# A change to a kernel

A Trainium2 kernel in raw Bass. Each change is traced through the code before it is run; then its result is given, and at the end why.

## The inputs

From the reference program:

~~~python
D_MODEL = 1024
BATCH = 1
SEQ = 2048
DEPTH = 1
POOL_WINDOWS = (2, 4, 8, 16)
POOL_GROUP = D_MODEL // 16
D_A = POOL_GROUP * len(POOL_WINDOWS)
N_HEADS = 8
HEAD_DIM = 64
D_B = N_HEADS * HEAD_DIM
Q_BLOCK = 128
SSM_GROUP = 16
D_C = D_MODEL // 4
SSM_GROUPS = D_C // SSM_GROUP
SSM_STATE = 64
DT_MIN = 0.001
DT_MAX = 0.1
DEEPNORM_ALPHA = (2.0 * DEPTH) ** 0.25
DEEPNORM_BETA = (8.0 * DEPTH) ** -0.25
LN_EPS = 1e-5
N_BRANCHES = 3
IN_SIZES = (D_A, D_A,
            D_B, D_B, D_B,
            N_HEADS,
            D_B,
            D_C, D_C,
            N_BRANCHES * D_MODEL)
IN_SPLITS = tuple(int(v) for v in np.cumsum(IN_SIZES)[:-1])
D_IN = int(sum(IN_SIZES))
F_OFFSET = D_A * 2 + D_B * 3
kernel_name = "hybrid_pool_fox_s5_gated_deepnorm"
~~~

The reference program's inputs, by name, type and shape:

~~~text
x: float32 [1, 2048, 1024]
w_in: float32 [1, 1024, 6152]
b_in: float32 [1, 6152]
pool_w: float32 [1, 4, 64, 64]
pool_scale: float32 [1, 256]
ssm_a_re: float32 [1, 16, 64]
ssm_a_im: float32 [1, 16, 64]
ssm_log_dt: float32 [1, 16]
ssm_b_re: float32 [1, 16, 64, 16]
ssm_b_im: float32 [1, 16, 64, 16]
ssm_c_re: float32 [1, 16, 16, 64]
ssm_c_im: float32 [1, 16, 16, 64]
ssm_d: float32 [1, 256]
w_glu: float32 [1, 256, 256]
b_glu: float32 [1, 256]
w_up_a: float32 [1, 256, 1024]
w_up_b: float32 [1, 512, 1024]
w_up_c: float32 [1, 256, 1024]
w_out: float32 [1, 1024, 1024]
ln_g: float32 [1, 1024]
ln_b: float32 [1, 1024]
~~~

## The kernel

This version passes the check below. Parts that the changes do not touch are left out, as marked.

~~~python
from contextlib import ExitStack
import numpy as np
import concourse.bass as bass
from concourse import mybir
F32 = mybir.dt.float32
F32R = mybir.dt.float32r
BF16 = mybir.dt.bfloat16
ACT = mybir.ActivationFunctionType
ALU = mybir.AluOpType
AX_X = mybir.AxisListType.X
P = 128
D = 1024
S = 2048
KT = D // P
HALF = S // 2
BANK = 512
NCH = HALF // BANK
WINDOWS = (2, 4, 8, 16)
HEADS = 8
HD = 64
D_B = HEADS * HD
D_C = D // 4
GROUPS, GC = 16, 16
TAU = 8
# ... lines 25 to 33 stand in the diff
PI_C = TWO_PI - PI_A - PI_B
EARLY = 3
ROUND = 1.5 * 2.0 ** 23
def low_with_raw(nc, ctx, name, shape):
    low = ctx.enter_context(nc.sbuf_tensor(name, shape, F32R))
    raw = nc.alloc_sbuf_tensor_at(name + "_raw", shape, F32, offset=nc.sbuf_base - 4 * int(np.prod(shape[1:])))
    return low, raw
def stage_project(nc, io, scr, ident, x_hi, x_lo, x_raw, w_hi, w_lo, w_raw):
    with ExitStack() as ctx:
        def sb(name, shape, dt=F32):
# ... lines 44 to 53 stand in the diff
        carry = sb("carry", [P, 2, 16])
        pool_w = sb("pool_w", [P, 2, P])
        pool_s = sb("pool_s", [P, 2])
# ... lines 57 to 64 stand in the diff
        yT = u_sb[:].rearrange("p g c -> p (g c)").rearrange("p (j t) -> p j t", j=2)
        xs = sb("xs", [P, GROUPS, CHUNKS + 1])
# ... lines 67 to 70 left out
        kern = xw[0:GC, :, 0:P]
        fcum = m_in[0:HEADS].rearrange("p g c -> p (g c)")
# ... lines 73 to 78 left out
        rv_r, rv_i = (sb(n, [P, GROUPS, TAU]) for n in ("rv_r", "rv_i"))
        q_r, q_i, q_s = (sb(n, [P, 7, GROUPS]) for n in ("q_r", "q_i", "q_s"))
# ... lines 81 to 114 stand in the diff
                 (cx[0:64], io["c_re"]), (cx[64:P], io["c_im"]), (cy[0:64], io["c_im"]), (cy[64:P], io["c_re"]),
                 (dT[:], io["d_skip"]), (pool_s[:], io["pool_scale"]), (pool_edge[:], io["pool_edge"]),
# ... lines 117 to 120 left out
        def _(sp):
            def load_w(row, n):
                sp.dma_start(w_raw[n % 2][:], row).then_inc(w_loaded[n % 2], 16)
            def store(dst, hf, u, n):
                sp.wait_ge(tile_out, n + 1)
                sp.dma_start(dst[:, hf * HALF:(hf + 1) * HALF], zout[u][:]).then_inc(z_stored[u], 16)
            w_rows = io["w_tiles"].rearrange("m p (k c) -> (m p) k c", c=P)
            def row(i):
                return w_rows[i * P:(i + 1) * P]
            for hf in range(2):
                n0 = hf * T_HALF
                if hf == 0:
                    load_w(row(0), 0)
                else:
                    sp.wait_ge(tile_done, n0)
                for k in range(KT):
                    sp.dma_start(x_raw[:, k, :],
# ... lines 138 to 157 stand in the diff
                    load_w(row(u + hf * T_HALF), n + 2)
                    store(scr["qkvT"][(T_QKV - 2 + u) * P:(T_QKV - 1 + u) * P], hf, u, n)
            for u in range(2):
                sp.wait_ge(z_stored[u], 16 * (T_SIL + T_QKV))
                sp.wait_ge(w_loaded[u], 16 * (T_HALF + 1))
        @block.scalar
        def _(act):
            def split_w(par, loaded):
                act.wait_ge(w_loaded[par], loaded)
                act.activation(w_hi[par][:], w_raw[par][:], ACT.Copy).then_inc(w_split_hi, 1)
            def split_x(hf, ks):
                for k in ks:
                    act.wait_ge(x_loaded[k], 16 * (hf + 1))
                    act.activation(x_hi[:, k, :], x_raw[:, k, :], ACT.Copy).then_inc(x_split_hi, 1)
            for hf in range(2):
                n0 = hf * T_HALF
                if hf == 0:
# ... lines 175 to 185 stand in the diff
                    act.activation(dt[:], dt[:], ACT.Exp).then_inc(dt_ready, 1)
                    act.wait_ge(arg_ready, 1)
                    act.activation(mag[:], mag[:], ACT.Exp).then_inc(mag_ready, 1)
# ... lines 189 to 204 stand in the diff
                    act.wait_ge(f_exp, 1)
                    act.activation(zf[:], zf[:], ACT.Ln, bias=1.0).then_inc(f_ln, 1)
# ... lines 207 to 210 left out
                for j in range(2):
                    act.wait_ge(yT_in, 2 * (2 * hf + j + 1))
                    act.activation(yT[:, j, :], yT[:, j, :], ACT.Gelu_apprx_tanh).then_inc(gelu_done, 1)
# ... lines 214 to 224 left out
        def _(dve):
# ... lines 226 to 230 left out
            def split_w(par, n):
                dve.wait_ge(w_split_hi, n + 1)
                dve.tensor_tensor(w_lo[par][:], w_raw[par][:], w_hi[par][:].bitcast(F32),
                                  ALU.subtract).then_inc(w_split, 1)
# ... lines 235 to 239 left out
            def bank(name, hf, i):
                n = uses[name, hf] + i
                dve.wait_ge(aux_full, n + 1)
                return aux_ps[n % 4]
            def discretise():
                tt, ts, stt = dve.tensor_tensor, dve.tensor_scalar, dve.scalar_tensor_tensor
                dve.wait_ge(dt_ready, 1)
                tt(mag[:], are[:], dt[:], ALU.mult).then_inc(arg_ready, 1)
                link(tt(ang[:], aim[:], dt[:], ALU.mult))
                link(ts(rnd[:], ang[:], 1.0 / TWO_PI, ROUND, ALU.mult, ALU.add))
                link(ts(rnd[:], rnd[:], -ROUND, None, ALU.add))
                link(stt(red[:], rnd[:], -PI_A, ang[:], ALU.mult, ALU.add))
                link(stt(red[:], rnd[:], -PI_B, red[:], ALU.mult, ALU.add))
                link(stt(red[:], rnd[:], -PI_C, red[:], ALU.mult, ALU.add))
                ts(red[:], red[:], 3.1415925, -3.1415925, ALU.min, ALU.max).then_inc(ang_ready, 1)
                tt(den[:], are[:], are[:], ALU.mult)
                link(tt(t0[:], aim[:], aim[:], ALU.mult))
                link(tt(den[:], den[:], t0[:], ALU.add))
                link(dve.reciprocal(den[:], den[:]))
                dve.wait_ge(mag_ready, 1)
                dve.wait_ge(sin_ready, 2)
                tt(abi[:], mag[:], sn[:], ALU.mult)
                link(stt(t0[:], sh[:], -2.0, sh[:], ALU.mult, ALU.mult))
                link(tt(t0[:], t0[:], mag[:], ALU.mult))
                link(tt(abr[:], t0[:], mag[:], ALU.add))
                link(ts(nr[:], abr[:], -1.0, None, ALU.add))
                tt(t0[:], nr[:], are[:], ALU.mult)
                tt(t1[:], abi[:], aim[:], ALU.mult)
                tt(t2[:], abi[:], are[:], ALU.mult)
                link(tt(t3[:], nr[:], aim[:], ALU.mult))
                tt(t0[:], t0[:], t1[:], ALU.add)
                link(tt(t2[:], t2[:], t3[:], ALU.subtract))
                tt(cr[:], t0[:], den[:], ALU.mult)
                tt(ci[:], t2[:], den[:], ALU.mult).then_inc(coefs, 1)
            def window_sums(hf):
                N = 16 + HALF
                for i in range(2):
# ... lines 277 to 287 left out
                    dve.scalar_tensor_tensor(u[0:64, 16:N], pool_a[0:64, 16:N], 1.0 / WINDOWS[2 * i],
                                             u[0:64, 16:N], ALU.mult, ALU.subtract)
# ... lines 290 to 300 stand in the diff
                    dve.memset(xs[:, :, 0:1], 0.0)
                    link(dve.memset(xw[:, :, 0:1], 0.0))
                for i in range(4):
                    ps = bank("v", hf, i)
                    src = ps[:].rearrange("p (g c) -> p g c", g=4)
                    g4 = slice(4 * i, 4 * i + 4)
                    dve.tensor_copy(xs[:, g4, 1:CHUNKS + 1], src)
                    dve.tensor_copy(xw[0:64, g4, 1:CHUNKS + 1], src[64:P])
                    dve.tensor_copy(xw[64:P, g4, 1:CHUNKS + 1], src[0:64]).then_inc(aux_free, 1)
                dve.wait_ge(aux_free, uses["v", hf] + 4)
                dve.nop().then_inc(v_ready, 1)
            dve.memset(one[:], 1.0)
            for hf in range(2):
                n0 = hf * T_HALF
                if hf == 0:
# ... lines 316 to 324 stand in the diff
                        dve.memset(pool_u[i][:, 0:16], 0.0)
# ... lines 326 to 362 stand in the diff
                with dve.Fori(1 - hf, T_SIL // 2) as i:
                    for u in range(2):
                        gated(i, u)
                for i in range(4):
                    ps = bank("pool", hf, i)
# ... lines 368 to 374 stand in the diff
                                        ps[:]).then_inc(aux_free, 1)
                    for i in range(4):
                        ps = bank("kern", 0, i)
                        dve.tensor_copy(kern[:, 4 * i:4 * i + 4, :], ps[0:GC, :].rearrange("p (g c) -> p g c", g=4)
                                        ).then_inc(aux_free, 1)
                    link(dve.tensor_tensor(bb[0:GC, :, :], ident[0:GC, 0:GC].unsqueeze(1).broadcast_to([GC, GROUPS, GC]),
                                           dT[:].unsqueeze(2).broadcast_to([GC, GROUPS, GC]), ALU.mult))
                    dve.wait_ge(aux_free, uses["kern", 0] + 4)
                    dve.tensor_tensor(kern[:, :, 0:GC], kern[:, :, 0:GC], bb[0:GC, :, :], ALU.add
# ... lines 384 to 399 stand in the diff
                    dve.wait_ge(tile_done, n + 1)
                    dve.wait_ge(z_stored[u], 8 * (hf + 1) * (T_SIL + T_QKV) - 16 * ((back + 1) // 2))
                    dve.tensor_scalar(zout[u][:], tile_ps[u][:], bias[:, T_HALF - back:T_HALF - back + 1],
                                      None, ALU.add).then_inc(tile_out, 1)
                def next_split(back):
                    split_w(back % 2, n0 + T_HALF - back + 2)
                def glu_combine():
                    for i in range(4):
                        ps = bank("glu", hf, i)
                        dve.tensor_scalar(glu_v[:, i // 2, (i % 2) * BANK:(i % 2 + 1) * BANK], ps[:],
                                          glu_b[:, i // 2:i // 2 + 1], None, ALU.add).then_inc(glu_in, 1)
                        dve.wait_ge(glu_in, 4 * hf + i + 1)
                        dve.nop().then_inc(aux_free, 1)
                    for e in range(2):
                        dve.wait_ge(glu_sig, 2 * hf + e + 1)
                        dve.tensor_tensor(glu_v[:, e, :], glu_v[:, e, :], yT[:, e, :], ALU.mult).then_inc(glu_out, 1)
                if hf == 0:
                    tile_from_end(4)
                    next_split(4)
# ... lines 419 to 432 stand in the diff
                    ps = bank("y", hf, i)
                    dst = zs_y[:, :, 64 * i:64 * i + 64].rearrange("p t (g h) -> p g t h", g=4)
                    dve.tensor_copy(dst, ps[:].rearrange("p (g t h) -> p g t h", g=4, t=TAU)).then_inc(aux_free, 1)
# ... lines 436 to 440 left out
                for i in range(4):
                    ps = bank("yT", hf, i)
                    dst = yT[:, i // 2, :].rearrange("p (c t) -> p t c", t=TAU)[:, 4 * (i % 2):4 * (i % 2) + 4, :]
# ... lines 444 to 458 left out
        def _(pe):
            def open_bank(name, hf, i):
                n = uses[name, hf] + i
                if n >= 4:
                    pe.wait_ge(aux_free, n - 3)
                return aux_ps[n % 4]
            def project(par, n, hf=None):
                pe.wait_ge(w_split, n + 1)
                for k in range(KT):
                    if hf is not None:
                        pe.wait_ge(x_split, hf * KT + k + 1)
                    for j, (w, x) in enumerate(((w_hi, x_hi), (w_lo, x_hi), (w_hi, x_lo))):
                        for c in range(NCH):
                            last = pe.matmul(tile_ps[par][:, c * BANK:(c + 1) * BANK], w[par][:, k, :],
# ... lines 473 to 488 stand in the diff
                        last = pe.matmul(ps[:, g * P:(g + 1) * P], m_in[:, 4 * i + g, :], u_sb[:, 4 * i + g, :],
                                         start=True, stop=True)
                    last.then_inc(aux_full, 1)
            for hf in range(2):
                n0 = hf * T_HALF
# ... lines 494 to 518 stand in the diff
                for i in range(4):
                    ps = open_bank("pool", hf, i)
# ... lines 521 to 527 stand in the diff
                        for g in range(4):
                            last = pe.transpose(ps[:, g * P:(g + 1) * P], xs[:, 4 * i + g, 0:P], ident[:])
                        last.then_inc(aux_full, 1)
                    pe.wait_ge(out_table, 1)
                    for i in range(4):
                        ps = open_bank("kern", 0, i)
                        for g in range(4):
                            last = pe.matmul(ps[0:GC, g * P:(g + 1) * P], bb[:, 4 * i + g, :],
                                             m_out[:, 4 * i + g, 0:TAU, :], start=True, stop=True)
                        last.then_inc(aux_full, 1)
# ... lines 538 to 545 stand in the diff
                def glu():
                    pe.wait_ge(gelu_done, 2 * (hf + 1))
                    for i in range(4):
# ... lines 549 to 552 left out
                                             start=(j == 0), stop=(j == 1))
                        last.then_inc(aux_full, 1)
# ... lines 555 to 568 stand in the diff
                    ps = open_bank("y", hf, i)
                    for g in range(4):
# ... lines 571 to 574 left out
                    last.then_inc(aux_full, 1)
# ... lines 576 to 590 left out
        def _(pool):
# ... lines 592 to 601 left out
            def tables():
# ... lines 603 to 646 left out
                tt(win, win, part, ALU.add).then_inc(in_table, 1)
                pool.wait_ge(in_table, 1)
                for g in range(0, GROUPS, 8):
# ... lines 650 to 652 left out
                    tt(m_out[:, g8], over_h(po_r[:, g8], TAU + 1), over_t(cx[:, g8], TAU + 1), ALU.mult)
                    link(tt(part, over_h(po_i[:, g8], TAU + 1), over_t(cy[:, g8], TAU + 1), ALU.mult))
# ... lines 655 to 662 stand in the diff
                i = q_s[:, j, :].unsqueeze(2).broadcast_to([P, GROUPS, n])
# ... lines 664 to 671 left out
            def store_mix(row0, now, src, done):
                pool.dma_start(scr["mixT"][row0:row0 + P, now], src).then_inc(done, 16)
            def store_pooled(now, hf):
                pool.wait_ge(aux_free, uses["pool", hf] + 4)
                for i in range(2):
                    store_mix(i * P, now, pool_u[i][:, 16:], pool_stored)
# ... lines 678 to 683 stand in the diff
            for w in range(4):
                a = 64 * (w % 2)
                pool.dma_start(pool_w[a:a + 64, w // 2, a:a + 64], io["pool_w"][w]).then_inc(pool_w_in, 16)
# ... lines 687 to 734 left out
        before, done = done, done + counts[s]
# ... lines 736 to 744 left out
G_TILES = T_GATE // PHASE_HEADS
# ... lines 746 to 749 left out
def stage_attend(nc, io, scr, ident, ident_b, mask, x_hi, x_lo, x_raw, gw_hi, gw_lo, gw_raw, early_raw, early_at):
    fill_counts, fill_ends, w_splits = fill_plan()
    with ExitStack() as ctx:
        def sb(name, shape, dt=F32):
            return ctx.enter_context(nc.sbuf_tensor(name, shape, dt))
        def sem(name):
            return ctx.enter_context(nc.semaphore(name))
# ... lines 757 to 791 left out
        def pieces(t):
            n0 = sum(-(-(a + 1) // 4) for a in range(t))
# ... lines 794 to 800 left out
        def _(sp):
            w_rows = io["w_tiles"].rearrange("m p (k c) -> (m p) k c", c=P)
            def load_w(first_row, par):
                sp.dma_start(gw_raw[par][:], w_rows[bass.ds(first_row, P)]).then_inc(gw_loaded[par], 16)
            def store(row, now, m2, c):
                sp.wait_ge(g_ready, m2 + (NCH + 1))
                sp.dma_start(scr["gateT"][bass.ds(row, P), now + c * BANK:now + (c + 1) * BANK],
                             g_out[c][:]).then_inc(g_stored[c], 16)
            for c in range(NCH):
                sp.sem_inc(g_stored[c], 16)
            sp.dma_start(g_bias[:], io["b_tiles"][:, T_HALF:T_HALF + T_GATE]).then_inc(gb_loaded, 16)
# ... lines 812 to 883 left out
            def split_w(at, j):
                act.wait_ge(gw_loaded[j % 2], at(G_TILES * 8, 16 * (j // 2 + 1)))
                act.activation(gw_hi[j % 2][:], gw_raw[j % 2][:], ACT.Copy).then_inc(gw_split_hi, 1)
# ... lines 887 to 945 left out
        def _(dve):
            def split_w(at, j):
                dve.wait_ge(gw_split_hi, at(G_TILES, j + 1))
                dve.tensor_tensor(gw_lo[j % 2][:], gw_raw[j % 2][:], gw_hi[j % 2][:].bitcast(F32),
                                  ALU.subtract).then_inc(gw_split, 1)
# ... lines 951 to 976 left out
            def before(phase):
# ... lines 978 to 980 left out
                else:
                    for c in range(NCH):
                        for k in range(KT):
                            cols = slice(c * BANK, (c + 1) * BANK)
# ... lines 985 to 1118 left out
def stage_merge(nc, io, scr, out, early_raw, early_at):
    with ExitStack() as ctx:
        def sb(name, shape, dt=F32):
            return ctx.enter_context(nc.sbuf_tensor(name, shape, dt))
        def sem(name):
            return ctx.enter_context(nc.semaphore(name))
# ... lines 1125 to 1132 left out
        wo_lo, wo_raw = low_with_raw(nc, ctx, "wo_lo", [P, KT, D])
# ... lines 1134 to 1142 left out
        fix = [sb(f"fix{m}", [P, 1]) for m in range(2)]
        rstd = [sb(f"rstd{m}", [P, 1]) for m in range(2)]
        u_ps = [ctx.enter_context(nc.psum_tensor(f"u_ps{i}", [P, 4, BLOCK], F32)) for i in range(2)]
        h_ps = [ctx.enter_context(nc.psum_tensor(f"h_ps{m}", [P, D], F32)) for m in range(2)]
        wu_loaded = [sem(f"wu_loaded{i}") for i in range(EARLY, KT)]
        wo_loaded = [sem(f"wo_loaded{i}") for i in range(KT)]
        gate_loaded = [sem(f"gate_loaded{i}") for i in range(RING)]
        mix_loaded = [sem(f"mix_loaded{g}") for g in range(YG)]
        xt_loaded = [sem(f"xt_loaded{m}") for m in range(2)]
        out_stored = [sem(f"out_stored{m}") for m in range(2)]
        (ln_loaded, passed, wu_high, wu_split, wo_high, wo_split, wo_split_v, prod, y_high, y_split, lifted, weighted, part_sum, merged,
         m_high, m_split, h_full, h_sum, h_stats, h_mean, h_var, h_root, h_rstd, h_norm, h_scaled, h_out) = (
            sem(n) for n in (
# ... lines 1156 to 1168 left out
        def _(sp):
# ... lines 1170 to 1189 left out
            def body(b, first, last):
                if not first and not last:
                    sp.wait_ge(y_split, b * YG + YG)
                    load_mix(b + 1)
                for d in range(KT):
                    sp.wait_ge(m_split, b * KT + (d + 1))
                    if d + RING < KT:
                        load_gate(b, d + RING)
                    elif not last:
                        load_gate(b + 1, d + RING - KT)
                    if first and d < KT // 2:
                        for k in range(2 * d, 2 * d + 2):
                            sp.dma_start(wo_raw[:, k, :], io["w_out"][:, k, :]).then_inc(wo_loaded[k], 16)
                if first:
                    load_mix(1)
            blocks(sp, body)
        @block.scalar
        def _(act):
            def split_wu(i):
                if i >= EARLY:
                    act.wait_ge(wu_loaded[i - EARLY], 16)
                act.activation(wu_hi[:, i], wu_raw[i], ACT.Copy).then_inc(wu_high, 1)
            def split_wo(k):
                act.wait_ge(wo_loaded[k], 16)
                act.activation(wo_hi[:, k], wo_raw[:, k], ACT.Copy).then_inc(wo_high, 1)
            def split_y(b):
                for g in range(YG):
                    act.wait_ge(prod, b * YG + (g + 1))
                    act.activation(group(y_hi, g), mix[g][:], ACT.Copy).then_inc(y_high, 1)
# ... lines 1219 to 1395 left out
def prelude(nc, ident, ident_b, mask):
    with nc.semaphore("made") as made, nc.Block() as block:
        @block.gpsimd
        def _(pool):
            pool.memset(ident[:], 0.0).then_inc(made, 1)
# ... lines 1401 to 1403 left out
            for m in (ident, ident_b):
                pool.affine_select(out=m[:], in_=m[:], compare_op=ALU.not_equal, fill=1.0, base=0,
# ... lines 1406 to 1412 stand in the diff
        ident = ctx.enter_context(nc.sbuf_tensor("ident", [P, P], F32))
# ... lines 1414 to 1419 left out
        with ExitStack() as x_ctx:
            x_hi = x_ctx.enter_context(nc.sbuf_tensor("x_hi", [P, KT, HALF], F32R))
            x_lo, x_raw = low_with_raw(nc, x_ctx, "x_lo", [P, KT, HALF])
# ... lines 1423 to 1428 left out
            stage_merge(nc, io, scr, out, early_raw, early_at)
def lay_out(inputs):
# ... lines 1431 to 1438 stand in the diff
        return np.ascontiguousarray(t).reshape(m.shape[1] // width, P, -1)
    def c(x):
        return np.ascontiguousarray(x)
    edge = np.ones((P, 2, 16), np.float32)
    for n, win in enumerate(WINDOWS):
        t = np.arange(16)
        edge[64 * (n % 2):64 * (n % 2) + 64, n // 2, :] = win / np.minimum(t + 1, win)
# ... lines 1446 to 1452 stand in the diff
        "d_skip": c(a["ssm_d"].reshape(GROUPS, GC).T),
        "pool_w": c(a["pool_w"]), "pool_scale": c(a["pool_scale"].reshape(2, P).T), "pool_edge": edge,
# ... lines 1455 to 1459 left out
def kernel(**inputs):
# ... lines 1461 to 1464 left out
    io = {n: nc.dram_tensor(f"in_{n}", a.shape, F32, kind="ExternalInput").ap() for n, a in arrays.items()}
# ... lines 1466 to 1469 left out
~~~

## The check

Each version is built for the chip and then run in the instruction-level simulator with its race detector on. The run must end, and the outputs must be finite and agree with the reference within bounds. A version can fail by a data race, a semaphore race, a deadlock, NaN or inf, wrong values, a read of memory that it has not written, or a refusal by the build. The simulator fills memory that was never written with NaN and refuses most reads of bytes that still belong to an earlier tile.

## Change 1, to the kernel above

~~~diff
--- before.py
+++ after.py
@@ -25,9 +25,11 @@
 CHUNKS = HALF // TAU
 ALPHA = 2.0 ** 0.25
 EPS = 1e-5
-T_ZA, T_SIL, T_QKV, T_GATE = 2, 8, 12, 24
-T_HALF = T_ZA + T_SIL + T_QKV
-ZCF = D_C + HEADS
+T_ZC, T_ZA, T_SIL, T_QKV, T_GATE = 2, 2, 8, 12, 24
+T_SIL0 = T_ZC + T_ZA
+T_QKV0 = T_SIL0 + T_SIL
+T_HALF = T_QKV0 + T_QKV
+F_LOW = 32
 TWO_PI = 6.283185307179586
 PI_A = 6.28125
 PI_B = 0.0019350051879882812
@@ -44,10 +46,11 @@
             return ctx.enter_context(nc.sbuf_tensor(name, shape, dt))
         def sem(name):
             return ctx.enter_context(nc.semaphore(name))
-        wcf_hi = sb("wcf_hi", [P, KT, ZCF], F32R)
-        wcf_lo, wcf_raw = low_with_raw(nc, ctx, "wcf_lo", [P, KT, ZCF])
+        wf_raw = sb("wf_raw", [P, KT, HEADS])
+        wf_st = sb("wf_st", [P, KT, P], F32R)
+        f_bias = sb("f_bias", [HEADS, 1])
         bias = sb("bias", [P, T_HALF])
-        bcf = sb("bcf", [P, ZCF])
+        scratch = sb("scratch", [P, 2, HALF])
         sig = sb("sig", [P, HALF])
         zout = [sb(f"zout{i}", [P, HALF]) for i in range(2)]
         pool_u = [sb(f"pool_u{i}", [P, 16 + HALF]) for i in range(2)]
@@ -57,8 +60,8 @@
         pool_edge = sb("pool_edge", [P, 2, 16])
         tmp = sb("tmp", [P, 2, 16 + HALF])
         pool_a, pool_b = tmp[:, 0, :], tmp[:, 1, :]
-        zs = sb("zs", [P, GROUPS, TAU, GC])
-        zs_flat = zs[:].rearrange("p g t h -> p (g t h)")
+        zs = sb("zs", [P, 2, HALF])
+        zs_flat = zs[:].rearrange("p j n -> p (j n)")
         zs_y = zs_flat.rearrange("p (t c) -> p t c", t=TAU)
         glu_v = zs_flat.rearrange("p (e t) -> p e t", e=2)
         u_sb = sb("u_sb", [P, GROUPS, CHUNKS])
@@ -81,34 +84,33 @@
         sgn = sb("sgn", [P, 2])
         glu_w = sb("glu_w", [P, 2, D_C])
         glu_b = sb("glu_b", [P, 2])
-        zf = sb("zf", [P, 2, TAU, HEADS])
-        zf_m = sb("zf_m", [P, 2, TAU, HEADS])
+        zf = sb("zf", [HEADS, S])
         one = sb("one", [HEADS, 1])
         tile_ps = [ctx.enter_context(nc.psum_tensor(f"tile_ps{i}", [P, HALF], F32)) for i in range(2)]
         aux_ps = [ctx.enter_context(nc.psum_tensor(f"aux_ps{i}", [P, BANK], F32)) for i in range(4)]
         x_loaded = [sem(f"x_loaded{k}") for k in range(KT)]
         w_loaded = [sem(f"w_loaded{i}") for i in range(2)]
         z_stored = [sem(f"z_stored{i}") for i in range(2)]
-        (x_split_hi, x_split, w_split_hi, w_split, cf_loaded, cf_split_hi, cf_split, consts, pool_w_zero, pool_w_in,
+        (x_split_hi, x_split, w_split_hi, w_split, f_loaded, f_zero, f_split_hi, f_split, f_low, consts, pool_w_zero, pool_w_in,
          tile_done, tile_out, sig_ready, aux_full, aux_free, pool_stored, glu_stored, dve_step, pool_step, dt_ready,
          arg_ready, mag_ready, ang_ready, sin_ready, coefs, in_table, out_table, kern_ready, toep_zero, toep_set,
-         pooled, v_ready, scanned, glu_in, glu_sig, glu_out, yT_in, gelu_done, f_arg, f_exp, f_ln,
+         pooled, v_ready, zc_out, zc_stored, u_loaded, scanned, glu_in, glu_sig, glu_out, yT_in, gelu_done, f_arg, f_exp, f_ln,
          f_done, f_stored) = (
             sem(n) for n in (
-                "x_split_hi", "x_split", "w_split_hi", "w_split", "cf_loaded", "cf_split_hi", "cf_split", "consts",
+                "x_split_hi", "x_split", "w_split_hi", "w_split", "f_loaded", "f_zero", "f_split_hi", "f_split", "f_low", "consts",
                 "pool_w_zero", "pool_w_in", "tile_done", "tile_out", "sig_ready", "aux_full", "aux_free",
                 "pool_stored", "glu_stored", "dve_step", "pool_step", "dt_ready", "arg_ready", "mag_ready", "ang_ready",
                 "sin_ready", "coefs", "in_table", "out_table", "kern_ready", "toep_zero", "toep_set", "pooled",
-                "v_ready", "scanned", "glu_in", "glu_sig", "glu_out", "yT_in", "gelu_done", "f_arg",
+                "v_ready", "zc_out", "zc_stored", "u_loaded", "scanned", "glu_in", "glu_sig", "glu_out", "yT_in", "gelu_done", "f_arg",
                 "f_exp", "f_ln", "f_done", "f_stored"))
         uses, at = {}, 0
         for hf in range(2):
-            first = (("pool", 4), ("u", 4), ("in_table", 4), ("kern", 4), ("v", 4))
-            second = (("u", 4), ("v", 4), ("pool", 4), ("forget", 4))
-            for name, n in (("cf", TAU), *(second if hf else first), ("y", 4), ("yT", 4), ("glu", 4)):
+            first = (("pool", 4), ("in_table", 4), ("kern", 4), ("v", 4))
+            second = (("v", 4), ("pool", 4))
+            for name, n in (("f", NCH), *(second if hf else first), ("y", 4), ("yT", 4), ("glu", 4)):
                 uses[name, hf] = at
                 at += n
-        SMALL = [(bias[:], io["b_tiles"][:, 0:T_HALF]), (bcf[:], io["b_cf"].partition_broadcast(P)),
+        SMALL = [(bias[:], io["b_tiles"][:, 0:T_HALF]), (f_bias[:], io["b_f"]),
                  (are[0:64], io["a_re"]), (are[64:P], io["a_re"]), (aim[0:64], io["a_im"]), (aim[64:P], io["a_im"]),
                  (dt[:], io["log_dt"].partition_broadcast(P)),
                  (bx[0:64], io["b_re"]), (bx[64:P], io["b_im"]), (by[0:64], io["b_im"]), (by[64:P], io["b_re"]),
@@ -138,20 +140,31 @@
                                  io["xT"][k * P:(k + 1) * P, hf * HALF:(hf + 1) * HALF]).then_inc(x_loaded[k], 16)
                 if hf == 0:
                     load_w(row(1), 1)
-                    sp.dma_start(wcf_raw[:], io["w_cf"]).then_inc(cf_loaded, 16)
-                for i in range(T_ZA):
+                    sp.dma_start(wf_raw[:], io["w_f"]).then_inc(f_loaded, 16)
+                for i in range(T_SIL0):
                     sp.wait_ge(tile_done, n0 + i + 1)
                     load_w(row(i + 2), n0 + i + 2)
+                    if i < T_ZC:
+                        sp.wait_ge(zc_out, hf * T_ZC + i + 1)
+                        sp.dma_start(scr["zcT"][i * P:(i + 1) * P, hf * HALF:(hf + 1) * HALF],
+                                     zs[:, i]).then_inc(zc_stored, 16)
+                    if i == T_ZC - 1:
+                        sp.wait_ge(zc_stored, 16 * T_ZC * (hf + 1))
+                        if hf == 1:
+                            sp.wait_ge(glu_out, 2)
+                        chunks = scr["zcT"].rearrange("(g h) (f t c) -> f t h g c", h=GC, f=2, t=TAU)
+                        for t in range(TAU):
+                            sp.dma_start(u_sb[GC * t:GC * (t + 1)], chunks[hf, t]).then_inc(u_loaded, 16)
                 with sp.Fori(0, T_SIL // 2) as i:
                     for u in range(2):
-                        sp.wait_ge(tile_done, i * 2 + (n0 + T_ZA + u + 1))
-                        load_w(w_rows[bass.ds(i * (2 * P) + (T_ZA + u + 2) * P, P)], u)
-                        store(scr["silT"][bass.ds(i * (2 * P) + u * P, P)], hf, u, i * 2 + (n0 + T_ZA + u))
+                        sp.wait_ge(tile_done, i * 2 + (n0 + T_SIL0 + u + 1))
+                        load_w(w_rows[bass.ds(i * (2 * P) + (T_SIL0 + u + 2) * P, P)], u)
+                        store(scr["silT"][bass.ds(i * (2 * P) + u * P, P)], hf, u, i * 2 + (n0 + T_SIL0 + u))
                 with sp.Fori(0, T_QKV // 2 - 1) as i:
                     for u in range(2):
-                        sp.wait_ge(tile_done, i * 2 + (n0 + T_ZA + T_SIL + u + 1))
-                        load_w(w_rows[bass.ds(i * (2 * P) + (T_ZA + T_SIL + u + 2) * P, P)], u)
-                        store(scr["qkvT"][bass.ds(i * (2 * P) + u * P, P)], hf, u, i * 2 + (n0 + T_ZA + T_SIL + u))
+                        sp.wait_ge(tile_done, i * 2 + (n0 + T_QKV0 + u + 1))
+                        load_w(w_rows[bass.ds(i * (2 * P) + (T_QKV0 + u + 2) * P, P)], u)
+                        store(scr["qkvT"][bass.ds(i * (2 * P) + u * P, P)], hf, u, i * 2 + (n0 + T_QKV0 + u))
                 for u in range(2):
                     n = n0 + T_HALF - 2 + u
                     sp.wait_ge(tile_done, n + 1)
@@ -175,11 +188,12 @@
                     split_w(0, 16)
                     split_x(0, range(KT))
                     split_w(1, 16)
-                    act.wait_ge(cf_loaded, 16)
-                    act.activation(wcf_hi[:], wcf_raw[:], ACT.Copy).then_inc(cf_split_hi, 1)
+                    act.wait_ge(f_loaded, 16)
+                    act.wait_ge(f_zero, 1)
+                    act.activation(wf_st[:, :, 0:HEADS], wf_raw[:], ACT.Copy).then_inc(f_split_hi, 1)
                     for dst, src in SMALL:
                         act.dma_start(dst, src).then_inc(consts, 16)
-                for i in range(T_ZA):
+                for i in range(2):
                     split_w(i, 8 * n0 + 32)
                 if hf == 0:
                     act.wait_ge(consts, n_consts)
@@ -189,16 +203,18 @@
                     act.wait_ge(ang_ready, 1)
                     act.activation(sn[:], red[:], ACT.Sin).then_inc(sin_ready, 1)
                     act.activation(sh[:], red[:], ACT.Sin, scale=0.5).then_inc(sin_ready, 1)
+                for i in range(2):
+                    split_w(i, 8 * n0 + 48)
                 with act.Fori(0, T_SIL // 2) as i:
                     for u in range(2):
-                        act.wait_ge(tile_done, i * 2 + (n0 + T_ZA + u + 1))
-                        act.wait_ge(tile_out, i * 2 + (n0 + T_ZA + u))
+                        act.wait_ge(tile_done, i * 2 + (n0 + T_SIL0 + u + 1))
+                        act.wait_ge(tile_out, i * 2 + (n0 + T_SIL0 + u))
                         act.activation(sig[:], tile_ps[u][:], ACT.Sigmoid,
-                                       bias=bias[:, bass.ds(i * 2 + (T_ZA + u), 1)]).then_inc(sig_ready, 1)
-                        split_w(u, i * 16 + (8 * n0 + 48))
+                                       bias=bias[:, bass.ds(i * 2 + (T_SIL0 + u), 1)]).then_inc(sig_ready, 1)
+                        split_w(u, i * 16 + (8 * (n0 + T_SIL0) + 32))
                 with act.Fori(0, T_QKV // 2 - 2) as i:
                     for u in range(2):
-                        split_w(u, i * 16 + (8 * (n0 + T_SIL) + 48))
+                        split_w(u, i * 16 + (8 * (n0 + T_QKV0) + 32))
                 if hf == 1:
                     act.wait_ge(f_arg, 1)
                     act.activation(zf[:], zf[:], ACT.Exp, scale=-1.0).then_inc(f_exp, 1)
@@ -290,11 +306,23 @@
                     link(dve.scalar_tensor_tensor(u[64:P, 16:N], pool_b[64:P, 16:N], 1.0 / WINDOWS[2 * i + 1],
                                                   u[64:P, 16:N], ALU.mult, ALU.subtract))
                 dve.nop().then_inc(pooled, 1)
-            def chunk_inputs(hf):
-                for i in range(4):
-                    ps = bank("u", hf, i)
-                    dve.tensor_copy(u_sb[:, 4 * i:4 * i + 4, :].rearrange("p g c -> p (g c)"), ps[:]
-                                    ).then_inc(aux_free, 1)
+            def scan_input(hf, i):
+                if hf == 1 and i == 0:
+                    dve.wait_ge(glu_stored, 32)
+                n = hf * T_HALF + i
+                dve.wait_ge(tile_done, n + 1)
+                dve.tensor_scalar(zs[:, i].rearrange("p (t c) -> p t c", t=TAU),
+                                  tile_ps[i][:].rearrange("p (c t) -> p t c", t=TAU), bias[:, i:i + 1], None,
+                                  ALU.add).then_inc(zc_out, 1)
+                dve.wait_ge(zc_out, hf * T_ZC + i + 1)
+                dve.nop().then_inc(tile_out, 1)
+            def forget_logits(hf):
+                for c in range(NCH):
+                    ps = bank("f", hf, c)
+                    z = zf[:, hf * HALF + c * BANK:hf * HALF + (c + 1) * BANK]
+                    dve.tensor_copy(z, ps[F_LOW:F_LOW + HEADS, :]).then_inc(f_low, 1)
+                    dve.wait_ge(f_low, hf * NCH + c + 1)
+                    dve.scalar_tensor_tensor(z, ps[0:HEADS, :], f_bias[:], z, ALU.add, ALU.add).then_inc(aux_free, 1)
             def state_inputs(hf):
                 if hf == 0:
                     dve.wait_ge(toep_set, 16 * TAU)
@@ -316,9 +344,9 @@
                     split_w(0, 0)
                     split_x(0, range(KT))
                     split_w(1, 1)
-                    dve.wait_ge(cf_split_hi, 1)
-                    dve.tensor_tensor(wcf_lo[:], wcf_raw[:], wcf_hi[:].bitcast(F32),
-                                      ALU.subtract).then_inc(cf_split, 1)
+                    dve.wait_ge(f_split_hi, 1)
+                    dve.tensor_tensor(wf_st[:, :, F_LOW:F_LOW + HEADS], wf_raw[:], wf_st[:, :, 0:HEADS].bitcast(F32),
+                                      ALU.subtract).then_inc(f_split, 1)
                     dve.wait_ge(consts, n_consts)
                 def pooling_input(i):
                     if hf == 0:
@@ -326,37 +354,29 @@
                     else:
                         dve.wait_ge(pool_stored, 32)
                         dve.tensor_copy(pool_u[i][:, 0:16], carry[:, i, :])
-                    dve.wait_ge(tile_done, n0 + i + 1)
-                    dve.tensor_scalar(pool_u[i][:, 16:16 + HALF], tile_ps[i][:], bias[:, i:i + 1], None,
+                    dve.wait_ge(tile_done, n0 + T_ZC + i + 1)
+                    dve.tensor_scalar(pool_u[i][:, 16:16 + HALF], tile_ps[i][:], bias[:, T_ZC + i:T_ZC + i + 1], None,
                                       ALU.add).then_inc(tile_out, 1)
+                for i in range(T_ZC):
+                    scan_input(hf, i)
+                    split_w(i, n0 + i + 2)
+                if hf == 0:
+                    discretise()
+                forget_logits(hf)
                 pooling_input(0)
-                split_w(0, n0 + 2)
-                if hf == 0:
-                    pooling_input(1)
-                    split_w(1, 3)
-                for t in range(TAU):
-                    ps = bank("cf", hf, t)
-                    if hf == 1 and t == 0:
-                        dve.wait_ge(glu_stored, 32)
-                    dve.tensor_tensor(zs[:, :, t, :], ps[:, 0:D_C].rearrange("p (g h) -> p g h", g=GROUPS),
-                                      bcf[:, 0:D_C].rearrange("p (g h) -> p g h", g=GROUPS), ALU.add)
-                    dve.tensor_tensor(zf[:, hf, t, :], ps[:, D_C:ZCF], bcf[:, D_C:ZCF],
-                                      ALU.add).then_inc(aux_free, 1)
-                if hf == 0:
-                    discretise()
-                else:
-                    pooling_input(1)
-                    chunk_inputs(1)
+                split_w(0, n0 + 4)
+                if hf == 1:
                     state_inputs(1)
-                    split_w(1, n0 + 3)
+                pooling_input(1)
+                split_w(1, n0 + 5)
                 window_sums(hf)
                 def gated(i, u, first=False):
                     if not first:
                         dve.wait_ge(z_stored[u], i * 16 + 8 * hf * (T_SIL + T_QKV))
                     dve.wait_ge(sig_ready, i * 2 + (hf * T_SIL + u + 1))
-                    dve.scalar_tensor_tensor(zout[u][:], tile_ps[u][:], bias[:, bass.ds(i * 2 + (T_ZA + u), 1)],
+                    dve.scalar_tensor_tensor(zout[u][:], tile_ps[u][:], bias[:, bass.ds(i * 2 + (T_SIL0 + u), 1)],
                                              sig[:], ALU.add, ALU.mult).then_inc(tile_out, 1)
-                    split_w(u, i * 2 + (n0 + T_ZA + u + 2))
+                    split_w(u, i * 2 + (n0 + T_SIL0 + u + 2))
                 if hf == 0:
                     for u in range(2):
                         gated(0, u, first=True)
@@ -368,7 +388,6 @@
                     dve.tensor_scalar(pool_u[i // 2][:, 16 + (i % 2) * BANK:16 + (i % 2 + 1) * BANK], ps[:], pool_s[:, i // 2:i // 2 + 1], None,
                                       ALU.mult).then_inc(aux_free, 1)
                 if hf == 0:
-                    chunk_inputs(0)
                     for i in range(4):
                         ps = bank("in_table", 0, i)
                         dve.tensor_copy(m_in[:, 4 * i:4 * i + 4, :].rearrange("p g c -> p (g c)"),
@@ -384,16 +403,16 @@
                                       ).then_inc(kern_ready, 1)
                     state_inputs(0)
                 if hf == 1:
-                    dve.tensor_scalar(zf_m[:], zf[:], 0.0, None, ALU.min)
+                    dve.tensor_scalar(fcum, zf[:], 0.0, None, ALU.min)
                     link(dve.scalar_tensor_tensor(zf[:], zf[:], -1.0, zf[:], ALU.mult, ALU.max))
                     dve.nop().then_inc(f_arg, 1)
                 with dve.Fori(0, T_QKV // 2 - 2) as i:
                     for u in range(2):
-                        dve.wait_ge(tile_done, i * 2 + (n0 + T_ZA + T_SIL + u + 1))
+                        dve.wait_ge(tile_done, i * 2 + (n0 + T_QKV0 + u + 1))
                         dve.wait_ge(z_stored[u], i * 16 + 8 * (hf * (T_SIL + T_QKV) + T_SIL))
-                        dve.tensor_scalar(zout[u][:], tile_ps[u][:], bias[:, bass.ds(i * 2 + (T_ZA + T_SIL + u), 1)],
+                        dve.tensor_scalar(zout[u][:], tile_ps[u][:], bias[:, bass.ds(i * 2 + (T_QKV0 + u), 1)],
                                           None, ALU.add).then_inc(tile_out, 1)
-                        split_w(u, i * 2 + (n0 + T_ZA + T_SIL + u + 2))
+                        split_w(u, i * 2 + (n0 + T_QKV0 + u + 2))
                 def tile_from_end(back):
                     u = back % 2
                     n = n0 + T_HALF - back
@@ -419,14 +438,9 @@
                     tile_from_end(3)
                 else:
                     dve.wait_ge(f_ln, 1)
-                    dve.tensor_tensor(zf_m[:], zf_m[:], zf[:], ALU.subtract).then_inc(f_arg, 1)
+                    dve.tensor_tensor(fcum, fcum, zf[:], ALU.subtract).then_inc(f_arg, 1)
                     tile_from_end(4)
-                    for i in range(4):
-                        ps = bank("forget", 1, i)
-                        dst = fcum[:, (i // 2) * HALF:(i // 2 + 1) * HALF].rearrange("p (c t) -> p t c", t=TAU)
-                        dve.tensor_copy(dst[:, 4 * (i % 2):4 * (i % 2) + 4, :],
-                                        ps[0:HEADS, :].rearrange("p (t c) -> p t c", t=4)).then_inc(aux_free, 1)
-                    dve.wait_ge(aux_free, uses["y", 1])
+                    dve.wait_ge(f_arg, 2)
                     dve.tensor_tensor_scan(fcum, one[:].broadcast_to([HEADS, S]), fcum, 0.0, ALU.mult,
                                            ALU.add).then_inc(f_done, 1)
                 for i in range(4):
@@ -473,16 +487,19 @@
                                              x[:, k, c * BANK:(c + 1) * BANK], start=(k == 0 and j == 0),
                                              stop=(k == KT - 1 and j == 2))
                 last.then_inc(tile_done, 1)
-            def chunk_inputs(hf):
-                pe.wait_ge(aux_free, uses["cf", hf] + TAU)
-                for i in range(4):
-                    ps = open_bank("u", hf, i)
-                    for g in range(4):
-                        last = pe.transpose(ps[:, g * P:(g + 1) * P],
-                                            zs[:, 4 * i + g].rearrange("p t h -> p (t h)"), ident[:])
+            def forget_logits(hf):
+                pe.wait_ge(f_split, 1)
+                for c in range(NCH):
+                    ps = open_bank("f", hf, c)
+                    for k in range(KT):
+                        for j, x in enumerate((x_hi, x_lo)):
+                            last = pe.matmul(ps[:], wf_st[:, k, :], x[:, k, c * BANK:(c + 1) * BANK],
+                                             start=(k == 0 and j == 0), stop=(k == KT - 1 and j == 1))
                     last.then_inc(aux_full, 1)
             def state_inputs(hf):
-                pe.wait_ge(aux_free, uses["u", hf] + 4)
+                pe.wait_ge(u_loaded, 16 * TAU * (hf + 1))
+                if hf == 0:
+                    pe.wait_ge(aux_free, uses["in_table", 0] + 4)
                 for i in range(4):
                     ps = open_bank("v", hf, i)
                     for g in range(4):
@@ -494,25 +511,19 @@
                 if hf == 1:
                     pe.wait_ge(tile_out, n0 - 1)
                 project(0, n0, hf)
-                if hf == 0:
-                    project(1, 1)
-                    pe.wait_ge(cf_split, 1)
-                for t in range(TAU):
-                    ps = open_bank("cf", hf, t)
-                    for k in range(KT):
-                        for j, (x, w) in enumerate(((x_hi, wcf_hi), (x_hi, wcf_lo), (x_lo, wcf_hi))):
-                            last = pe.matmul(ps[:, 0:ZCF], x[:, k, t:HALF:TAU], w[:, k, :],
-                                             start=(k == 0 and j == 0), stop=(k == KT - 1 and j == 2))
-                    last.then_inc(aux_full, 1)
                 if hf == 1:
                     pe.wait_ge(tile_out, n0)
-                    project(1, n0 + 1)
-                    chunk_inputs(1)
-                    state_inputs(1)
+                project(1, n0 + 1)
+                forget_logits(hf)
+                for i in range(T_ZA):
+                    pe.wait_ge(tile_out, n0 + i + 1)
+                    project(i, n0 + T_ZC + i)
+                    if hf == 1 and i == 0:
+                        state_inputs(1)
                 with pe.Fori(0, T_SIL // 2) as i:
                     for u in range(2):
-                        pe.wait_ge(tile_out, i * 2 + (n0 + T_ZA + u - 1))
-                        project(u, i * 2 + (n0 + T_ZA + u))
+                        pe.wait_ge(tile_out, i * 2 + (n0 + T_SIL0 + u - 1))
+                        project(u, i * 2 + (n0 + T_SIL0 + u))
                 if hf == 0:
                     pe.wait_ge(pool_w_in, 64)
                 pe.wait_ge(pooled, hf + 1)
@@ -521,7 +532,6 @@
                     pe.matmul(ps[:], pool_w[:, i // 2, :], pool_u[i // 2][:, 16 + (i % 2) * BANK:16 + (i % 2 + 1) * BANK],
                               start=True, stop=True).then_inc(aux_full, 1)
                 if hf == 0:
-                    chunk_inputs(0)
                     pe.wait_ge(in_table, 1)
                     for i in range(4):
                         ps = open_bank("in_table", 0, i)
@@ -538,8 +548,8 @@
                     state_inputs(0)
                 with pe.Fori(0, T_QKV // 2 - 2) as i:
                     for u in range(2):
-                        pe.wait_ge(tile_out, i * 2 + (n0 + T_ZA + T_SIL + u - 1))
-                        project(u, i * 2 + (n0 + T_ZA + T_SIL + u))
+                        pe.wait_ge(tile_out, i * 2 + (n0 + T_QKV0 + u - 1))
+                        project(u, i * 2 + (n0 + T_QKV0 + u))
                 def tile_from_end(back):
                     pe.wait_ge(tile_out, n0 + T_HALF - back - 1)
                     project(back % 2, n0 + T_HALF - back)
@@ -555,14 +565,6 @@
                 tile_from_end(4)
                 if hf == 0:
                     tile_from_end(3)
-                if hf == 1:
-                    pe.wait_ge(f_arg, 2)
-                    for i in range(4):
-                        ps = open_bank("forget", 1, i)
-                        for t in range(4):
-                            last = pe.transpose(ps[0:HEADS, t * P:(t + 1) * P], zf_m[:, i // 2, 4 * (i % 2) + t, :],
-                                                ident[:])
-                        last.then_inc(aux_full, 1)
                 pe.wait_ge(scanned, hf + 1)
                 pe.wait_ge(toep_set, 16 * TAU)
                 for i in range(4):
@@ -655,8 +657,7 @@
                     link(tt(m_out[:, g8], m_out[:, g8], part, ALU.add))
                 pool.nop().then_inc(out_table, 1)
             def combine(hf, j, dst, src, n):
-                cf = wcf_raw[:].rearrange("p k c -> p (k c)")
-                other = (cf[:, 0:HALF], cf[:, HALF:2 * HALF]) if hf else (tmp[:, 0, :], tmp[:, 1, :])
+                other = (scratch[:, 0, :], scratch[:, 1, :])
                 t = [a[:, 0:GROUPS * n] for a in (zs_flat[:, 0:HALF], zs_flat[:, HALF:2 * HALF], *other)]
                 t = [a.rearrange("p (g n) -> p g n", g=GROUPS) for a in t]
                 r = q_r[:, j, :].unsqueeze(2).broadcast_to([P, GROUPS, n])
@@ -678,6 +679,7 @@
             for rows, c, v in ((slice(0, 64), 0, -1.0), (slice(64, P), 0, 1.0), (slice(0, 64), 1, 1.0),
                                (slice(64, P), 1, -1.0)):
                 link(pool.memset(sgn[rows, c:c + 1], v))
+            pool.memset(wf_st[:].bitcast(F32), 0.0).then_inc(f_zero, 1)
             pool.memset(toep[:], 0.0).then_inc(toep_zero, 1)
             pool.memset(pool_w[:], 0.0).then_inc(pool_w_zero, 1)
             pool.wait_ge(pool_w_zero, 1)
@@ -1406,7 +1408,7 @@
                                    pattern=[[-1, P]], channel_multiplier=1)
             pool.affine_select(out=mask[:], in_=mask[:], compare_op=ALU.is_ge, fill=-1e30, base=0,
                                pattern=[[-1, P]], channel_multiplier=1)
-SCRATCH = {"mixT": (D, S), "silT": (D, S), "qkvT": (3 * D_B, S), "gateT": (3 * D, S), "fcum": (HEADS, S)}
+SCRATCH = {"zcT": (D_C, S), "mixT": (D, S), "silT": (D, S), "qkvT": (3 * D_B, S), "gateT": (3 * D, S), "fcum": (HEADS, S)}
 def hybrid_trunk(nc, io, out, stages=3):
     scr = {n: nc.dram_tensor(n, shape, F32, kind="Internal").ap() for n, shape in SCRATCH.items()}
     with ExitStack() as ctx:
@@ -1431,8 +1433,7 @@
     a = {k: np.asarray(v)[0] for k, v in inputs.items()}
     cuts = np.cumsum([256, 256, D_B, D_B, D_B, HEADS, D_B, D_C, D_C, 3 * D])
     (za, ga, q, k, v, zf, gb, zc, gc, zg) = np.split(np.arange(cuts[-1]), cuts[:-1])
-    cols = np.concatenate([za, ga, gb, gc, q, k, v, zg])
-    cf = np.concatenate([zc, zf])
+    cols = np.concatenate([zc, za, ga, gb, gc, q, k, v, zg])
     w, b = a["w_in"], a["b_in"]
     def by_rows(m, width):
         t = m.reshape(m.shape[0] // P, P, m.shape[1] // width, width).transpose(2, 1, 0, 3)
@@ -1446,7 +1447,7 @@
     return {
         "xT": c(a["x"].T), "x_tok": c(a["x"]),
         "w_tiles": by_rows(w[:, cols], P), "b_tiles": c(b[cols].reshape(-1, P).T),
-        "w_cf": c(w[:, cf].reshape(KT, P, ZCF).transpose(1, 0, 2)), "b_cf": c(b[cf][None]),
+        "w_f": c(w[:, zf].reshape(KT, P, HEADS).transpose(1, 0, 2)), "b_f": c(b[zf][:, None]),
         "a_re": c(a["ssm_a_re"].T), "a_im": c(a["ssm_a_im"].T), "log_dt": c(a["ssm_log_dt"][None]),
         "b_re": c(a["ssm_b_re"].transpose(1, 0, 2)), "b_im": c(a["ssm_b_im"].transpose(1, 0, 2)),
         "c_re": c(a["ssm_c_re"].transpose(2, 0, 1)), "c_im": c(a["ssm_c_im"].transpose(2, 0, 1)),
~~~

### Trace

1. Hunks in order.
 - Constants: T_ZC=2, T_SIL0=4, T_QKV0=12, T_HALF=24, F_LOW=32.
 - Buffers: `wcf_*`, `bcf` and `zf_m` go. `wf_raw`, `wf_st`, `f_bias` and `scratch` arrive. `zs` becomes [P,2,1024] and `zf` [8,2048].
 - Semaphores and `uses`: "cf", "u" and "forget" go and "f" comes; `f_zero`, `f_low`, `zc_out`, `zc_stored` and `u_loaded` are new.
 - SP: four leading tiles, a store to `zcT`, eight loads into `u_sb`.
 - ACT: forget weights to `wf_st`, two more weight splits, new thresholds.
 - DVE: `scan_input` and `forget_logits`, new order, `fcum` in place of `zf_m`.
 - PE: `forget_logits`; transposes removed; new waits.
 - Pool: `combine` uses `scratch`; `wf_st` is zeroed.
 - Host: `zcT` scratch, column order, `w_f`, `b_f`.

2. Do the weight counts agree? The SP loads tiles 0,1, then 2..5 for i=0..3, then 6..13, 14..23, and the tail 24,25. ACT waits for 16, 32, then 48. The first SIL trip waits for 8*4+32=64, the fourth load on a parity, which is tile 6. The last SIL trip gives 48+64=112, tile 12. The first QKV trip gives 8*12+32=128, tile 14. In half 1, tile 26 needs load 14 on its parity, and 8*24+32=224=16*14. All agree, and T_HALF is even, so parity holds. `load_w` follows `tile_done` of the old tile.

3. Can PE overwrite a tile bank early? Tile 2 waits for `tile_out` 1, tile 3 for 2, and tile 4 for 4-1=3. Half 1 starts with 23 for tile 24 and 24 for tile 25. In `scan_input` the increment sits on a nop, and the Trainium skill's PSUM page says a nop is no completion signal. Here `dve.wait_ge(zc_out, hf * T_ZC + i + 1)` stands before it, and `zc_out` is attached to the reading instruction, so the count is honest. Store waits use n+1 with n = n0+4+u and n0+12+u, which match.

4. Is the auxiliary bank numbering consistent? Half 0: f 0, pool 2, in_table 6, kern 10, v 14, y 18, yT 22, glu 26. Half 1: f 30, v 32, pool 36, y 40, yT 44, glu 48. PE opens f, then v after the first ZA tile in half 1, then pool. DVE consumes f, v, pool. Bank n=32 waits for `aux_free` 29, and 32 increments exist after f. Each f bank yields one increment, on its second reader, after the first reader was waited on through `f_low`.

5. Does the DRAM round trip order and place its data? `zs` takes "p (c t) -> p t c", so a row of `zcT` is t-major. `chunks[hf,t]` is [h=16,g=16,c=128] from row 16g+h, into partitions 16t..16t+15. The removed transposes also gave partition t*16+h. Two stores share `zc_stored`, and the wait is 32, then 64, the complete totals. The DMA page of the Trainium skill requires waiting for full completion before a dependent DMA, and that wait stands between store and load. PE waits for `u_loaded` 128, then 256, again all eight loads. Each load has 256 runs of 512 bytes, far below the descriptor limit.

6. Is `u_sb` or `zs` overwritten while read? `yT` is `u_sb`. Before half 1's loads the SP waits for `glu_out` 2, both DVE products of half 0; PE's glu reads precede them through `aux_full`. `zs` is `glu_v`, and `scan_input(1,0)` waits for `glu_stored` 32, both stores of half 0. `combine` overwrites `zs_flat` only after v; v follows `u_loaded`, which follows `zc_stored`. That chain orders it behind the SP's read of `zs`. Half 0's `u_sb` write is earlier than before; aliases in the omitted definitions cannot be tested here.

7. Can the queues deadlock? Half 0: PE does tiles 0 and 1, then waits for `f_split`. That needs ACT after `f_loaded` and `f_zero`, then DVE, none of which needs tile 0's output. DVE then drains tiles 0 and 1, splits 2 and 3, and runs `discretise`, whose ACT partners follow ACT's splits of 2 and 3. ACT's split of tile 4 needs `tile_done` 3, and PE reaches that without `discretise`. Half 1: PE finishes tile 26 and enters `state_inputs(1)`; the SP's loads need `zc_out` 4, `zc_stored` 64 and `glu_out` 2, none of which needs PE's `state_inputs(1)`. DVE consumes v after `pooling_input(0)`, whose tile 26 is complete. Tile 27 waits for `tile_out` 26, reached after both scan tiles. No cycle appears.

8. Are the forget values right? Columns 0..7 of `wf_st` hold high weights and 32..39 low ones. Multiplying both by x_hi and x_lo gives the full product over two row groups. `ps[32:40]` is copied to `zf`, then `ps[0:8]` plus `f_bias` plus `zf` is formed. The start partitions are 32 and 0, with at most one PSUM tensor input per instruction. `f_bias` is [8,1] from `b_f`, covered by the `consts` wait. Time is already in natural order, so removing the permutation is correct.

9. Who writes the rest of `wf_st`? Pool zeroes all of it and raises `f_zero`; ACT waits for it, DVE waits for ACT, and PE waits for DVE. No NaN columns reach the matmul. The memset writes F32 through a bitcast into an F32R tensor that a matmul reads. The printed lines elsewhere use separate raw handles for F32 writes, so a builder rule about rounded producers is conceivable. The Trainium skill does not say, and zero is exact in either format. This remains a residual risk of a refusal.

10. Is `fcum` safe earlier in half 1? It aliases `m_in`. PE's last visible read is `state_inputs(1)`, and DVE has consumed all four v banks before writing. `tensor_scalar(fcum, ...)` reads `zf`, then the linked in-place absolute value follows. The subtraction waits for `f_ln`, and the scan waits for `f_arg` 2, the count after nop and subtraction. The formula min(z,0)-ln(1+exp(-|z|)) stands.

11. Are x and `scratch` safe? PE's forget matmuls precede tile 23's completion, for which the SP waits (`tile_done` 24), so the x reload is ordered. `scratch` has only Pool's `combine` as a visible user. Removed bytes are 8448*2+1056+512*2=18976; added are 256+4096+4+8+8192+8192=20748. Growth of 1772 bytes is small, and no total can be formed.

12. Host layout: columns are zc 2, za 2, then ga, gb, gc making 8, qkv 12 and gates 24. Gate bias starts at 24, matching T_HALF.

13. Weighing: every count and ordering in the printed lines closes. The riskiest new access is the SP's load from `zcT` into `u_sb`, closed by `sp.wait_ge(zc_stored, 16 * T_ZC * (hf + 1))` and `sp.wait_ge(glu_out, 2)`. The main doubt is the F32 memset on the F32R weights at build time. A pass is forecast.

Verdict before the run: it passes the check (chance of passing: 66 in 100).

### Result

The version failed with a data race.

~~~text
RaceCondition: Single-core race (core 0)
READ(pool_u0) without proper synchronization with prior op WRITE(pool_u0) which is DVE instruction #47, but this READ is only synchronized with DVE instructions through #44.
Prior Instruction I-672 : DVE TensorScalarPtr wait:S[tile_done]>=3 out=[dt.float32@pool_u0_set+16:[[1040, 128], [1, 1024]]] in=[dt.float32@tile_ps0_set:[[1024, 128], [1, 1024]], dt.float32@bias_set+2:[[24, 128], [1, 1]]] op0=AluOpType.add reverse0=False op1=AluOpType.bypass reverse1=False apply_transpose=False is_tensor_scalar_addr=False is_scalar_tensor_tensor=False is_tensor_tensor_scan=False negate_second_output=False  update:S[tile_out]++1
Current Instruction I-680 : DVE TensorCopy out=[dt.float32@carry_set:[[32, 128], [1, 16]]] in=[dt.float32@pool_u0_set+1024:[[1040, 128], [1, 16]]] 
~~~

## Trying a fix

DVE write #47 into `pool_u0`, which waited for `tile_done` 3, is half 0's `pooling_input(0)`. The unordered reader is the DVE copy of its last 16 columns into `carry`, likely in `window_sums`. The last own-engine wait is `f_low` 2 in `forget_logits`, on copy #44; the bias add, the memset and the write follow as #45 to #47. No later wait covers them. The old order ran `discretise`, with its `link` waits, between; the change moved that call ahead of `pooling_input(0)`. Half 1 has the same slip: `state_inputs(1)` now precedes `pooling_input(1)`, leaving `pool_u1` uncovered. A repair must await both writes in both halves. One wait at the call of `window_sums` does so: `tile_out` then stands at `n0 + T_SIL0`, 4 or 28.

~~~diff
--- before.py
+++ after.py
@@ -370,4 +370,5 @@
                 pooling_input(1)
                 split_w(1, n0 + 5)
+                dve.wait_ge(tile_out, n0 + T_SIL0)
                 window_sums(hf)
                 def gated(i, u, first=False):
~~~

Two scan tiles and two pooling tiles raise `tile_out` to 4, or 28 in half 1, and the second pooling write carries the last of these increments. Waiting there covers both buffers, including their first 16 columns. Every visible increment of `tile_out` comes from DVE, and all of the awaited ones precede the wait, so it cannot deadlock. Later increments follow it. The remaining risk is a second fault further on, particularly through aliases in left-out lines. Chance of passing: 80 in 100.

The patched version stopped with an error in the simulator.

~~~text
RuntimeError: Attempt to wait on semaphore #100 h_norm but uncleared and last updated by made
~~~

### A second try, on top of the first

The first fault is gone and another that it hid now shows: the simulated work reached `stage_merge`'s `h_norm` wait. The message says that semaphore #100, now `h_norm`, was last updated by `made` of `prelude` and never cleared. The allocator likely hands out unused numbers before released ones. The change took three names out of `stage_project` (`cf_loaded`, `cf_split_hi`, `cf_split`) and added eight, so later numbers moved by five and the supply ran out at `h_norm`; `h_scaled` and `h_out` follow it. A repair that frees numbers must free at least three. Five restore the old count: `f_zero` and `f_split_hi` become counts 1 and 2 of `f_split`, `link` replaces `f_low`, `tile_out` replaces `zc_out`, and `u_loaded` also counts the `zcT` stores. Clearing only `made` would leave those two.

~~~diff
--- before.py
+++ after.py
@@ -92,15 +92,15 @@
         w_loaded = [sem(f"w_loaded{i}") for i in range(2)]
         z_stored = [sem(f"z_stored{i}") for i in range(2)]
-        (x_split_hi, x_split, w_split_hi, w_split, f_loaded, f_zero, f_split_hi, f_split, f_low, consts, pool_w_zero, pool_w_in,
+        (x_split_hi, x_split, w_split_hi, w_split, f_loaded, f_split, consts, pool_w_zero, pool_w_in,
          tile_done, tile_out, sig_ready, aux_full, aux_free, pool_stored, glu_stored, dve_step, pool_step, dt_ready,
          arg_ready, mag_ready, ang_ready, sin_ready, coefs, in_table, out_table, kern_ready, toep_zero, toep_set,
-         pooled, v_ready, zc_out, zc_stored, u_loaded, scanned, glu_in, glu_sig, glu_out, yT_in, gelu_done, f_arg, f_exp, f_ln,
+         pooled, v_ready, u_loaded, scanned, glu_in, glu_sig, glu_out, yT_in, gelu_done, f_arg, f_exp, f_ln,
          f_done, f_stored) = (
             sem(n) for n in (
-                "x_split_hi", "x_split", "w_split_hi", "w_split", "f_loaded", "f_zero", "f_split_hi", "f_split", "f_low", "consts",
+                "x_split_hi", "x_split", "w_split_hi", "w_split", "f_loaded", "f_split", "consts",
                 "pool_w_zero", "pool_w_in", "tile_done", "tile_out", "sig_ready", "aux_full", "aux_free",
                 "pool_stored", "glu_stored", "dve_step", "pool_step", "dt_ready", "arg_ready", "mag_ready", "ang_ready",
                 "sin_ready", "coefs", "in_table", "out_table", "kern_ready", "toep_zero", "toep_set", "pooled",
-                "v_ready", "zc_out", "zc_stored", "u_loaded", "scanned", "glu_in", "glu_sig", "glu_out", "yT_in", "gelu_done", "f_arg",
+                "v_ready", "u_loaded", "scanned", "glu_in", "glu_sig", "glu_out", "yT_in", "gelu_done", "f_arg",
                 "f_exp", "f_ln", "f_done", "f_stored"))
         uses, at = {}, 0
@@ -146,9 +146,9 @@
                     load_w(row(i + 2), n0 + i + 2)
                     if i < T_ZC:
-                        sp.wait_ge(zc_out, hf * T_ZC + i + 1)
+                        sp.wait_ge(tile_out, n0 + i + 1)
                         sp.dma_start(scr["zcT"][i * P:(i + 1) * P, hf * HALF:(hf + 1) * HALF],
-                                     zs[:, i]).then_inc(zc_stored, 16)
+                                     zs[:, i]).then_inc(u_loaded, 16)
                     if i == T_ZC - 1:
-                        sp.wait_ge(zc_stored, 16 * T_ZC * (hf + 1))
+                        sp.wait_ge(u_loaded, 16 * (T_ZC * (hf + 1) + TAU * hf))
                         if hf == 1:
                             sp.wait_ge(glu_out, 2)
@@ -190,6 +190,6 @@
                     split_w(1, 16)
                     act.wait_ge(f_loaded, 16)
-                    act.wait_ge(f_zero, 1)
-                    act.activation(wf_st[:, :, 0:HEADS], wf_raw[:], ACT.Copy).then_inc(f_split_hi, 1)
+                    act.wait_ge(f_split, 1)
+                    act.activation(wf_st[:, :, 0:HEADS], wf_raw[:], ACT.Copy).then_inc(f_split, 1)
                     for dst, src in SMALL:
                         act.dma_start(dst, src).then_inc(consts, 16)
@@ -314,13 +314,10 @@
                 dve.tensor_scalar(zs[:, i].rearrange("p (t c) -> p t c", t=TAU),
                                   tile_ps[i][:].rearrange("p (c t) -> p t c", t=TAU), bias[:, i:i + 1], None,
-                                  ALU.add).then_inc(zc_out, 1)
-                dve.wait_ge(zc_out, hf * T_ZC + i + 1)
-                dve.nop().then_inc(tile_out, 1)
+                                  ALU.add).then_inc(tile_out, 1)
             def forget_logits(hf):
                 for c in range(NCH):
                     ps = bank("f", hf, c)
                     z = zf[:, hf * HALF + c * BANK:hf * HALF + (c + 1) * BANK]
-                    dve.tensor_copy(z, ps[F_LOW:F_LOW + HEADS, :]).then_inc(f_low, 1)
-                    dve.wait_ge(f_low, hf * NCH + c + 1)
+                    link(dve.tensor_copy(z, ps[F_LOW:F_LOW + HEADS, :]))
                     dve.scalar_tensor_tensor(z, ps[0:HEADS, :], f_bias[:], z, ALU.add, ALU.add).then_inc(aux_free, 1)
             def state_inputs(hf):
@@ -345,5 +342,5 @@
                     split_x(0, range(KT))
                     split_w(1, 1)
-                    dve.wait_ge(f_split_hi, 1)
+                    dve.wait_ge(f_split, 2)
                     dve.tensor_tensor(wf_st[:, :, F_LOW:F_LOW + HEADS], wf_raw[:], wf_st[:, :, 0:HEADS].bitcast(F32),
                                       ALU.subtract).then_inc(f_split, 1)
@@ -490,5 +487,5 @@
                 last.then_inc(tile_done, 1)
             def forget_logits(hf):
-                pe.wait_ge(f_split, 1)
+                pe.wait_ge(f_split, 3)
                 for c in range(NCH):
                     ps = open_bank("f", hf, c)
@@ -499,5 +496,5 @@
                     last.then_inc(aux_full, 1)
             def state_inputs(hf):
-                pe.wait_ge(u_loaded, 16 * TAU * (hf + 1))
+                pe.wait_ge(u_loaded, 16 * (T_ZC + TAU) * (hf + 1))
                 if hf == 0:
                     pe.wait_ge(aux_free, uses["in_table", 0] + 4)
@@ -681,5 +678,5 @@
                                (slice(64, P), 1, -1.0)):
                 link(pool.memset(sgn[rows, c:c + 1], v))
-            pool.memset(wf_st[:].bitcast(F32), 0.0).then_inc(f_zero, 1)
+            pool.memset(wf_st[:].bitcast(F32), 0.0).then_inc(f_split, 1)
             pool.memset(toep[:], 0.0).then_inc(toep_zero, 1)
             pool.memset(pool_w[:], 0.0).then_inc(pool_w_zero, 1)
~~~

The stage returns to its earlier number of semaphores, with which the kernel passed. The merged counts close: `f_split` rises 1, 2, 3 along one chain, and `u_loaded` reaches 32, 160, 192 and 320, each awaited before the next group starts. `tile_out` now sits on the reading instruction itself. The risk lies in the left-out `link` and allocator, in three engines sharing `f_split`, and in final values that no run has yet compared. Chance of passing: 83 in 100.

The patched version passed the check.

The run confirms that the race and the stale `h_norm` wait are both gone; the patched version was not run on a chip. It cures both faults: the wait follows both pooling writes, and `stage_project` uses no more semaphores than before the change. It gives up five separate signals. "at least three" and "would leave those two" rest on left-out allocator lines, and the merged counts were not tried one by one. The first try said too much of half 1 and of "both writes in both halves". In half 1 `state_inputs(1)` still waits after the write of `pool_u0`. In both halves the `link` that ends the first pass of the loop in `window_sums` stands before the second pass reads `pool_u1`. So, as far as the printed lines show and if the left-out `link` waits for its instruction, only half 0's read of `pool_u0` was uncovered, and the added wait is spare in half 1.

## Why change 1 failed

The rule comes from the message: a DVE read needs a wait or an explicit drain that covers the earlier DVE write, and queue order alone does not count. In half 0 the older kernel had the "cf" loop after both pooling writes: its bank t=4 needed `aux_free` 1, raised by a later DVE instruction. In half 1 the `aux_free` wait of `state_inputs(1)` followed both writes.

The second rule also comes from a message: a wait may not use a semaphore number that an earlier holder left uncleared. Before the change the whole kernel ran without such a wait; the net growth of five names likely used up that margin.

On a chip, the Vector page measures stale same-engine reads but finds that one intervening DVE operation removes them. A split's `tensor_tensor` intervenes for each buffer, so probably only the checker objects; not run.

The trace in hindsight. Step 13 claimed "every count and ordering in the printed lines closes", but no step visited `pooling_input` to `window_sums` on DVE. Steps 3 and 7 followed `tile_out` only as PE's permission to reuse a PSUM tile, as the wait before a store and as a deadlock question. The trace never asked which wait covered DVE's own later SBUF read.

The diff showed the loss in half 0: `window_sums(hf)` now followed the second split directly. `scan_input` shows the expected form, with `dve.wait_ge(zc_out, ...)` before its nop. The end of `window_sums` is printed and reads `pool_a`, `pool_b` and `u`, with a `link` on the last step. The carry copy itself is left out, but `pooling_input` reads `carry` in half 1 and the sums must read `pool_u`.

Step 1 named five new semaphores, and step 11 weighed bytes, but no step counted semaphores. The printed tuples gave the growth of five; the margin left for it stood in no printed line.

The counts of steps 2, 4 and 11 hold. Step 9's doubt about a refusal did not materialise: the patched version keeps that memset.

To carry over. When work between a DVE write and a later DVE read is removed or moved ahead, check that some remaining wait still proves the write complete, directly or through another engine. Waits placed there for other purposes may have been the only cover. Count added semaphores against the kernel's whole supply as well as bytes.
